# Two-layer transformer trunk: half-step feed-forwards, two mixers, cross-attention to a memory

A Trainium2 kernel in Tile, and a series of changes to it. Each change is traced through the code, then its result is given.

The kernel keeps the activations `x` in SBUF as eight feature blocks of [128, 256] and passes them through feed-forwards, mixers and cross-attentions. Weights stream from `wflat` into `wr`, and ScalarE with VectorE or GpSimd splits them into a rounded part `wh` and a remainder `wl`, so that `mm3` builds each product from three matmuls. The eight PSUM banks are divided over the tags "mm" (3), "s" (2), "t" (2) and "o" (1); PE is scheduled by hand in code order, and Tile derives the semaphores from the order in which accesses are traced. `finish_dt` adds an output block to `x` and writes its gain-scaled split into `parts` for the next phase. In the feed-forwards the norm factor is applied after the products, through the tile `rb` that `spread` writes.

## The inputs

The reference program's inputs, by name, type and shape:

~~~text
x: float32 [1, 256, 1024]
mem: float32 [1, 256, 1024]
ffn_norm: float32 [2, 2, 1024]
ffn_w_gate: float32 [2, 2, 1024, 2816]
ffn_w_up: float32 [2, 2, 1024, 2816]
ffn_w_down: float32 [2, 2, 2816, 1024]
mix_norm: float32 [2, 1024]
ab_w_in: float32 [1, 1024, 3072]
ab_w_out: float32 [1, 1024, 1024]
diff_q_norm: float32 [1, 64]
diff_k_norm: float32 [1, 64]
diff_lambda_q1: float32 [1, 64]
diff_lambda_k1: float32 [1, 64]
diff_lambda_q2: float32 [1, 64]
diff_lambda_k2: float32 [1, 64]
diff_subln: float32 [1, 128]
mla_w_dq: float32 [1, 1024, 512]
mla_q_norm: float32 [1, 512]
mla_w_uq: float32 [1, 512, 1536]
mla_w_dkv: float32 [1, 1024, 288]
mla_kv_norm: float32 [1, 256]
mla_w_ukv: float32 [1, 256, 2048]
mla_qk_norm_q: float32 [1, 96]
mla_qk_norm_k: float32 [1, 96]
mla_w_o: float32 [1, 1024, 1024]
xm_norm: float32 [2, 1024]
xm_mem_norm: float32 [2, 1024]
xm_w_q: float32 [2, 1024, 512]
xm_w_kv: float32 [2, 1024, 1024]
xm_q_norm: float32 [2, 128]
xm_k_norm: float32 [2, 128]
xm_w_o: float32 [2, 512, 1024]
~~~

## The kernel

This version passes the check below. Parts that the changes do not touch are left out, as marked.

~~~python
import math
from collections import defaultdict
from contextlib import ExitStack, contextmanager
import numpy as np
import concourse.bass as bass
import concourse.tile as tile
from concourse import mybir
from concourse._compat import with_exitstack
F32 = mybir.dt.float32
F32R = mybir.dt.float32r
I32 = mybir.dt.int32
AF = mybir.ActivationFunctionType
ALU = mybir.AluOpType
AX = mybir.AxisListType
PSUM = bass.MemoryType.PSUM
P = 128
S = 256
D = 1024
KT = D // P
DFF = 2816
FT = DFF // P
EPS = 1e-6
LAMBDA_INIT = 0.8 - 0.6 * math.exp(-0.3 * 0)
ROPE_THETA = 10000.0
FF_GROUPS = ((0, 8), (8, 8), (16, 6))
G_FFN, G_MIX, G_XM, G_MEM = 0, 32, 48, 64
G_XQ, G_XK, G_SUB, G_CQ, G_CKV, G_MQ, G_MK = 80, 82, 84, 85, 89, 91, 92
NG = 93
R_DQ, R_DK, R_LQ1, R_LK1, R_LQ2, R_LK2, R_MQ, R_MK = 0, 64, 128, 192, 256, 320, 384, 480
NR = 576
C_ID, C_CA, C_SA, C_CM, C_SM, C_TRI, C_MQ, C_MK = 0, 128, 256, 384, 448, 512, 640, 768
NC_ = 1024
SLOTS_FFN = (10, 22)
FIRST = ("gate", 0, 0, 0)
SPLIT = 256
SPLIT_MIX = 512
DSTEP = 512
POOL_OF = {}
LOOK = 2
RAW = 2
BANKS = {"mm": 3, "s": 2, "t": 2, "o": 1}
WTIME = 4.41
SLOTS_MLA = (29, 11)
AB_ORDER = ('ka', 'qa', 'vb', 'va', 'k0', 'k1', 'v0')
T_ORDER = (0, 1)
KRAW = True
PREADD = True
EST_X0 = {'scale': 3.59, 'rq': 1.14, 'psd': 1.46, 'sp': 2.8, 'p1': 4.06, 'p2': 0, 'o': 1.32, 'src': 8.83}
EST_X1 = {'scale': 2.31, 'rq': 1.14, 'psd': 1.46, 'sp': 2.8, 'p1': 3.39, 'p2': 0.0, 'o': 1.18, 'src': 8.83}
EST_AB = {'b': 1.33, 'va': 1.47, 'rot': 14.92, 'st1': 6.44, 'st2': 0.14, 'z': 1.55, 'sto': 2.4, 'src': 0.79, 'T': 0.74, 'sp': 3.0, 'pc': 8.7, 'pcT': 1.4, 'po': 4.35, 'oa': 8.7, 'srco': 1.25}
PRIO_MLA = [1, 2, 4.2, 3.9, 4.4, 2.3]
PRIO_AB = [1, 6.1, 4.1, 6.9, 6.9, 0.5]
EST_MLA = {'latd': 1.52, 'scale': 11.0, 'r': 1.8, 'kr': 4.06, 'pk': 2.4, 'pv': 1.23, 'v': 1.73, 'k': 6.43, 'kT': 0.9, 'q': 7.82, 'qT': 2.38, 'cs': 3.11, 'sp': 6.25, 'p1': 3.36, 'p2': 0.68, 'p3': 0.75, 'o': 0.58, 'src': 0.8}
MLA_ORDER = (('k', 0), ('kv', 0), ('kv', 1), ('q', 0), ('q', 1), ('k', 1), ('q', 2), ('q', 3), ('v', 0))
HL = 3
COLUMNS = 28
X_AT = (COLUMNS, 0) + 7 * (COLUMNS,)
W_COLUMNS = {"ka": 28, "qa": 28, "va": 28, "vb": 28, "memk0": 28, "memv0": 28, "memk1": 28, "memv1": 28,
             "uq": 28, "ukv": 28, "qb": 56, "kb": 56}
SLOTS_MIX = (29, 11)
MEM_AT = (2, 4, 6, 8)
def _cols(w, c0, c1):
    k = w.shape[0] // P
    return w[:, c0:c1].reshape(k, P, c1 - c0).transpose(1, 0, 2).reshape(P, k * (c1 - c0))
def _halves(w, c0):
    return np.concatenate([_cols(w, c0, c0 + P), _cols(w, c0 + P, c0 + 2 * P)], 1)
def _plan():
    plan = []
    def add(key, width, fn):
        plan.append((key, width, fn))
    def ffn(l, j):
        for f in range(FT // 2):
            for nm in ("gate", "up"):
                cut = _halves if (nm, l, j, f) != FIRST else lambda w, c0: _cols(w, c0, c0 + 256)
                add((nm, l, j, f), 2048,
                    lambda a, nm=nm, f=f, cut=cut: cut(a["ffn_w_" + nm][l, j], f * 256))
        for dp in range(4):
            for g0, gn in FF_GROUPS:
                add(("down", l, j, dp, g0), gn * 256,
                    lambda a, dp=dp, g0=g0, gn=gn: _cols(
                        a["ffn_w_down"][l, j][g0 * P:(g0 + gn) * P], dp * 256, dp * 256 + 256))
    def simple(key, name, i, n, width=256):
        for c in range(n):
            add((key, c), 2048, lambda a, c=c: _cols(a[name][i], c * width, c * width + width))
    def halves(key, name, i, n, o=0):
        for c in range(n):
            add((key, c), 2048, lambda a, c=c: _halves(a[name][i], o + c * 256))
    def memkv(l, kind, cs=(0, 1)):
        for c in cs:
            c0 = c * 256 + (512 if kind == "v" else 0)
            add((f"mem{kind}{l}", c), 2048, lambda a, c0=c0: _cols(a["xm_w_kv"][l], c0, c0 + 256))
    ffn(0, 0)
    for key, c0 in (("qb", 1536), ("kb", 2048), *((k, {"vb": 2560, "qa": 0, "ka": 512, "va": 1024}.get(k)) for k in AB_ORDER)):
        if c0 is None:
            memkv(0, key[0], (int(key[1]),))
            continue
# ... lines 97 to 110 left out
    def ukv(a, hf):
        w = a["mla_w_ukv"][0].reshape(256, 16, 2, 64)[:, hf * 8:hf * 8 + 8]
        return _cols(w.transpose(0, 2, 1, 3).reshape(256, 1024), 0, 1024)
    for kind, i in MLA_ORDER:
        if kind == "v":
            memkv(1, "v", (i,))
        elif kind == "k":
            add(("memk1", i), 2048, lambda a, i=i: _cols(a["xm_w_kv"][1], i * 256, i * 256 + 256))
        elif kind == "kv":
            add(("ukv", i), 2048, lambda a, i=i: ukv(a, i))
        else:
# ... lines 122 to 129 left out
def trunk_kernel(ctx, tc, wflat, xT_d, xtok_d, memT_d, memtok_d, gains_d, rows_d, cst_d, out_d):
    nc = tc.nc
    V, A, PE, G = nc.vector, nc.scalar, nc.tensor, nc.gpsimd
    wpool = ctx.enter_context(tc.tile_pool(name="w", bufs=1))
    cpool = ctx.enter_context(tc.tile_pool(name="c", bufs=1))
    apool = ctx.enter_context(tc.tile_pool(name="a", bufs=1))
    ppool = ctx.enter_context(tc.tile_pool(name="p", bufs=1, space=PSUM))
    uid = [0]
    def nm(s):
        uid[0] += 1
        return f"{s}_{uid[0]}"
    def T(tag, shape, bufs, dt=F32, pool=apool):
        return pool.tile(shape, dt, tag=tag, bufs=bufs, name=nm(tag))
    ar = {}
    @contextmanager
    def arena(n32, n32r):
        with tc.tile_pool(name=nm("ar"), bufs=1) as pool:
            ar["f"] = [pool.tile([P, 512], F32, name=nm("slotf")) for _ in range(n32)]
            ar["rows"] = pool.tile([P, n32r * 512 + 64], F32R, name=nm("slotr"))
            ar["r"] = [ar["rows"][:, COLUMNS + i * 512:COLUMNS + (i + 1) * 512] for i in range(n32r)]
            ar["own"] = {}
            yield
            assert not ar["own"]
    def alloc(key):
        t = ar[key].pop(0)
        ar["own"][id(t)] = (key, t)
        return t
    def al():
        return alloc("f")
    def alr():
        return alloc("r")
    def rel(*ts):
        for t in ts:
            key, t = ar["own"].pop(id(t))
            ar[key].append(t)
    def sm():
        return T("sm", [P, 16], 24)
    def sl():
        return T("sl", [P, 16], 24)
    def ps_(tag):
        return T(tag, [P, 512], BANKS[tag], pool=ppool)
    plan = [(k, w) for k, w, _ in _plan()]
    index = {k: i for i, (k, _) in enumerate(plan)}
    offs, o = [], 0
    for _, w in plan:
        offs.append(o)
        o += P * w
    loaded = {}
    issued = [0]
    def buffers(i):
        key, w = plan[i]
        small = w <= 256
        sfx, width = ("s", 256) if small else ("", 2048)
        raw = T("wr" + sfx, [P, width], 1 if small else RAW, F32, wpool)
        if small:
            return (raw, *(T(n + sfx, [P, width], 1, F32R, wpool) for n in ("wh", "wl")))
        o = W_COLUMNS.get(key[0], 0)
        return (raw, *(T(n, [P, width + 64], HL, F32R, wpool)[:, o:o + width] for n in ("wh", "wl")))
    def issue(i):
        raw, hi, lo = buffers(i)
        w = plan[i][1]
        name = plan[i][0][0] if isinstance(plan[i][0], tuple) else plan[i][0]
        step = SPLIT if name in ("gate", "up", "down") else SPLIT_MIX
        np_ = 0 if name in ("gate", "up", "down") else POOL_OF.get(name, 512)
        dstep = w if name in ("gate", "up", "down") else DSTEP
        src = wflat[offs[i]:offs[i] + P * w].rearrange("(p w) -> p w", p=P)
        for a in range(0, w, step):
            if a % dstep == 0:
                b = min(a + dstep, w)
                nc.sync.dma_start(raw[:, a:b], src[:, a:b])
            b = min(a + step, w)
            A.copy(hi[:, a:b], raw[:, a:b])
            e = G if a >= w - np_ else V
            e.tensor_tensor(out=lo[:, a:b], in0=raw[:, a:b], in1=hi[:, a:b].bitcast(F32), op=ALU.subtract)
        loaded[i] = (hi, lo)
    first = []
    pin = tc.keep_in_program_order
    def issue_part(i, h, n):
        if h == 0:
            first[:] = buffers(i)
            loaded[i] = tuple(first[1:])
            issued[0] = i + 1
        raw, hi, lo = first
        w = plan[i][1]
        a0, a1 = h * (w // n), (h + 1) * (w // n)
        nc.sync.dma_start(raw[:, a0:a1], wflat[offs[i]:offs[i] + P * w].rearrange("(p w) -> p w", p=P)[:, a0:a1])
        return lambda: split_part(raw, hi, lo, a0, a1)
    def split_part(raw, hi, lo, a0, a1):
        for a in range(a0, a1, SPLIT):
            pin(A.copy(hi[:, a:a + SPLIT], raw[:, a:a + SPLIT]))
            pin(V.tensor_tensor(out=lo[:, a:a + SPLIT], in0=raw[:, a:a + SPLIT],
                                in1=hi[:, a:a + SPLIT].bitcast(F32), op=ALU.subtract))
    def weight(key, n):
        i = index[key]
        while issued[0] <= min(i + LOOK, len(plan) - 1):
            issue(issued[0])
            issued[0] += 1
        hi, lo = loaded.pop(i)
        w = plan[i][1]
        return (hi[:, :w].rearrange("p (k n) -> p k n", n=n), lo[:, :w].rearrange("p (k n) -> p k n", n=n))
    def mm3(out, a, b, first, last, **kw):
        PE.matmul(out, a[0], b[0], start=first, stop=False, **kw)
        PE.matmul(out, a[0], b[1], start=False, stop=False, **kw)
        PE.matmul(out, a[1], b[0], start=False, stop=last, **kw)
        spend(3 * 0.109 * b[0].shape[-1] / 256)
    x = cpool.tile([P, KT, S], F32, name="x")
    gains = cpool.tile([P, 96], F32, name="gains")
    small = cpool.tile([P, 32], F32, name="small")
    nc.sync.dma_start(x[:, 0:2, :], xT_d[:, 0:2, :])
    A.preload_act_table_set("silu_and_others")
    cst = cpool.tile([P, 512], F32, name="cst")
    ident = cst[:, C_ID:C_ID + P]
    ones = cpool.tile([P, P], F32, name="ones")
    G.memset(ones, 1.0)
    nones = cpool.tile([P, P], F32, name="nones")
    G.memset(nones, -1.0)
    pw = ps_("o")
    for _ in range(13):
        PE.matmul(pw[:, 0:P], ones, ones, start=True, stop=True)
    mhalf = small[:, 0:8]
    G.memset(mhalf, -0.5)
    def gcol(c):
        return gains[:, c:c + 1]
    mq = cpool.tile([P, P], F32R, name="mq")
    mk = cpool.tile([P, S], F32R, name="mk")
    def mask(sp, t, b, n):
        w = P if t == 0 else S
        PE.matmul(sp.rearrange("p (a b) -> p a b", b=w)[:, :, w - 64:w], mq[b:b + n], mk[b:b + n, 0:512 * 64 // w],
                  start=True, stop=False, skip_group_check=True)
    tabs = {}
    ntri = cpool.tile([P, P], F32R, name="ntri")
    gqk, gsub, nlam, lam = small[:, 8:9], small[:, 9:10], small[:, 10:11], small[:, 12:16]
    def setup():
        rows_a, rows_b = al(), al()
        nc.sync.dma_start(rows_a[:, 0:384], rows_d[:, 0:384])
        nc.sync.dma_start(rows_b[:, 0:192], rows_d[:, 384:576])
        def rows(c0, w):
            return rows_a[:, c0:c0 + w] if c0 < 384 else rows_b[:, c0 - 384:c0 - 384 + w]
        for dst, c0, w in ((mq, C_MQ, P), (mk, C_MK, S), (ntri, C_TRI, P)):
            tmp = al()
            nc.sync.dma_start(tmp[:, :w], cst_d[:, c0:c0 + w])
            V.tensor_copy(dst, tmp[:, :w])
            rel(tmp)
        def rope_tables(name, c_cos, c_sin, r_gain, d):
            h = d // 2
            ta = cpool.tile([P, 2, d], F32, name=name + "a")
            tb = cpool.tile([P, 2, d], F32, name=name + "b")
            cs = cst[:, c_cos:c_cos + 2 * d].rearrange("p (t d) -> p t d", d=d)
            sn = cst[:, c_sin:c_sin + 2 * d].rearrange("p (t d) -> p t d", d=d)
            g = rows(r_gain, d).unsqueeze(1).to_broadcast([P, 2, d])
            G.tensor_tensor(out=ta, in0=cs, in1=g, op=ALU.mult)
            G.tensor_tensor(out=tb[:, :, 0:h], in0=sn[:, :, 0:h], in1=g[:, :, h:d], op=ALU.mult)
            G.tensor_tensor(out=tb[:, :, h:d], in0=sn[:, :, h:d], in1=g[:, :, 0:h], op=ALU.mult)
            return ta, tb
        tabs["dq"] = rope_tables("dq", C_CA, C_SA, R_DQ, 64)
        tabs["dk"] = rope_tables("dk", C_CA, C_SA, R_DK, 64)
        tabs["mq"] = rope_tables("mq", C_CM, C_SM, R_MQ + 64, 32)
        tabs["mk"] = rope_tables("mk", C_CM, C_SM, R_MK + 64, 32)
        V.memset(gqk, 1.0)
        V.tensor_tensor(out=gqk[0:64], in0=gcol(G_MQ)[0:64], in1=gcol(G_MK)[0:64], op=ALU.mult)
        V.tensor_scalar(out=gsub, in0=gcol(G_SUB), scalar1=1.0 - LAMBDA_INIT, scalar2=None, op0=ALU.mult)
        lt = al()
        V.tensor_tensor(out=lt[:, 0:64], in0=rows(R_LQ1, 64), in1=rows(R_LK1, 64), op=ALU.mult)
        V.tensor_tensor(out=lt[:, 64:128], in0=rows(R_LQ2, 64), in1=rows(R_LK2, 64), op=ALU.mult)
        V.tensor_reduce(out=lam[:, 0:2], in_=lt[:, 0:128].rearrange("p (a b) -> p a b", b=64), axis=AX.X, op=ALU.add)
        rel(lt, rows_a, rows_b)
    def lambda_of():
        pin(A.activation(lam[:, 2:4], lam[:, 0:2], AF.Exp))
        V.tensor_tensor(out=nlam, in0=lam[:, 3:4], in1=lam[:, 2:3], op=ALU.subtract)
        V.tensor_scalar(out=nlam, in0=nlam, scalar1=-LAMBDA_INIT, scalar2=None, op0=ALU.add)
# ... lines 300 to 305 left out
    INF = float("inf")
    def spend(n):
        od.cost += n
    def take(tag):
        ps = ps_(tag)
        i = min(range(len(od.bank[tag])), key=lambda i: od.bank[tag][i])
        od.bank[tag][i] = INF
        od.own[id(ps)] = (tag, i, ps)
        return ps
    def drop(ps, dur):
        tag, i, _ = od.own.pop(id(ps))
        od.pend.append((lambda t, tag=tag, i=i: od.bank[tag].__setitem__(i, t), dur))
    def signal(ev, dur):
        od.pend.append((lambda t, ev=ev: setattr(ev, "t", t), dur))
    def spawn(prio, gen):
        t = Order()
        t.gen, t.prio, t.seq = gen, prio, len(od.all)
        od.all.append(t)
        t.req = next(gen)
        t.ready = od.now + od.cost + t.req.get("lat", 0.0)
        od.live.append(t)
    def start_of(t):
        s = t.ready
        for k, v in t.req.items():
            if k == "after":
                for e in v:
                    s = max(s, INF if e.t is None else e.t)
            elif k == "w":
                s = max(s, weight_ready(v))
            elif k in od.bank and v:
                s = max(s, sorted(od.bank[k])[v - 1])
        return s
    def weight_ready(key):
        i = index[key]
        for j in range(len(od.wready), i + 1):
            free = od.wfree.get(j - HL, 0.0 if j - HL < od.w0 else INF)
            if free == INF:
                return INF
            od.wready.append(max(od.wready[j - 1], free) + WTIME)
        return od.wready[i]
    def run(first, tasks):
# ... lines 347 to 369 left out
        assert not od.own
    def rsqrt(v, n, dst=None):
        y = (dst or sm())[:, :n]
        G.tensor_tensor(out=y, in0=v, in1=mhalf[:, 0:n], op=ALU.pow)
        return y
    def colsum(items, get):
        ps = get("t")
        for c, blocks in enumerate(items):
            for k, b in enumerate(blocks):
                PE.matmul(ps[:, 2 * c:2 * c + 2], b, ones[:, 0:2], start=k == 0, stop=k == len(blocks) - 1)
                spend(0.22)
        return ps, ps[:, 0:2 * len(items):2]
    def split(hi, lo, src, g):
        return (A.activation(hi, src, AF.Identity, scale=g),
                V.scalar_tensor_tensor(out=lo, in0=src, scalar=g, in1=hi.bitcast(F32), op0=ALU.mult,
                                       op1=ALU.subtract))
    def split1(hi, lo, src):
        A.copy(hi, src)
        V.tensor_tensor(out=lo, in0=src, in1=hi.bitcast(F32), op=ALU.subtract)
    def rpair():
        return alr(), alr()
# ... lines 391 to 393 left out
    parts = [cpool.tile([P, KT * S + 64], F32R, name="x" + h) for h in "hl"]
    x_at = list(X_AT)
    def begin_phase():
        st.at = x_at.pop(0)
        st.nxt = [None] * KT
        st.acc = None
    def finish_dt(dt, gc, ps=None, factor=1.0):
        xd = x[:, dt, :]
        if ps is not None:
            with tc.high_priority():
                V.scalar_tensor_tensor(out=xd, in0=ps, scalar=factor, in1=xd, op0=ALU.mult, op1=ALU.add)
        if gc is None:
            nc.sync.dma_start(out_d[:, dt, :], xd)
            return
        h, l = (z[:, st.at + dt * S:st.at + dt * S + S] for z in parts)
        st.nxt[dt] = (h, l)
        if ps is None:
            return split(h, l, xd, gcol(gc + dt))
        with tc.high_priority():
            split(h, l, xd, gcol(gc + dt))
        def square(dst):
            A.activation(dst, xd, AF.Square)
        if st.acc is None:
            st.acc = T("acc", [P, S], 2)
            square(st.acc)
        else:
            sq = T("sq", [P, S], 2)
            square(sq)
            G.tensor_tensor(out=st.acc, in0=st.acc, in1=sq, op=ALU.add)
    def finish_phase(need_rb):
        st.xg = st.nxt
        acc = st.acc
        st.rs, st.var = sl()[:, 0:2], sl()[:, 0:2]
        st.rb = T("rb", [P, S], 1) if need_rb else None
        def norm(get=ps_):
            ps, cs = colsum([[acc[:, t * P:(t + 1) * P]] for t in range(2)], get)
            v = st.var
            with tc.high_priority():
                V.tensor_scalar(out=v, in0=cs, scalar1=1.0 / D, scalar2=EPS, op0=ALU.mult, op1=ALU.add)
                rsqrt(v, 2, st.rs)
            return ps
        st.todo = [norm] + ([spread] if need_rb else [])
    def spread(get=ps_):
        dg = al()
        with tc.high_priority():
            for t in range(2):
                V.tensor_scalar(out=dg[:, t * P:(t + 1) * P], in0=ident, scalar1=st.rs[:, t:t + 1],
                                scalar2=None, op0=ALU.mult)
        ps = get("t")
        PE.matmul(ps[:, 0:S], ones, dg[:, 0:S], start=True, stop=True)
        spend(0.43)
        A.copy(st.rb, ps[:, 0:S])
        rel(dg)
        return ps
    def tick(n=1):
        for _ in range(n):
            if st.todo:
                st.todo.pop(0)()
    def norm_task(ev):
        rs, rb = ev["rs"], ev["rb"]
        todo = list(st.todo)
        yield dict(t=1, lat=5.0)
        drop(todo[0](take), 0.6)
        signal(rs, 1.6)
        if len(todo) > 1:
            yield dict(t=1, after=[rs], lat=4.0)
            drop(todo[1](take), 0.8)
            signal(rb, 1.0)
    def latent_scale(cs, n, dim, var, extra=1.0):
        per = n // 2
        e = sm()[:, 0:2]
        V.tensor_scalar(out=e, in0=var, scalar1=EPS / extra ** 2, scalar2=None, op0=ALU.mult)
        v = sm()[:, :n]
        for t in range(2):
            V.tensor_scalar(out=v[:, t * per:(t + 1) * per], in0=cs[:, t * per:(t + 1) * per],
                            scalar1=1.0 / (dim * extra ** 2), scalar2=e[:, t:t + 1], op0=ALU.mult, op1=ALU.add)
        return rsqrt(v, n, sl())
    def fm_first(xg):
        w = weight(FIRST, P)
        ps = ps_("mm")
        for k in range(KT):
            for j in range(2):
                mm3(ps[:, j * S:(j + 1) * S], (w[0][:, k * 2 + j, :], w[1][:, k * 2 + j, :]),
                    xg[k], k == j == 0, k == KT - 1, skip_group_check=True)
        return ps
    EARLY = [(j, k) for j in range(2) for k in range(KT - 3)] + [(j, k) for k in range(KT - 3, KT) for j in range(2)]
    PLAIN = [(j, k) for j in range(2) for k in range(KT)]
    def fm(w, xg, between=None, order=PLAIN):
        ps = ps_("mm")
        for j, k in order:
            if (j, k) == (1, 0) and between:
                between()
            mm3(ps[:, j * S:(j + 1) * S], (w[0][:, j * KT + k, :], w[1][:, j * KT + k, :]),
                xg[k], j == k == 0 if order is EARLY else k == 0, k == KT - 1, skip_group_check=order is EARLY)
        return ps
    def fm_g(key, xg, order=PLAIN):
        yield dict(w=key, mm=1)
        w = weight(key, P)
        ps = take("mm")
        for i, (j, k) in enumerate(order):
            mm3(ps[:, j * S:(j + 1) * S], (w[0][:, j * KT + k, :], w[1][:, j * KT + k, :]),
                xg[k], j == k == 0 if order is EARLY else k == 0, k == KT - 1, skip_group_check=order is EARLY)
            if i % 4 == 3 and i < 2 * KT - 1:
                yield {}
        done(key)
        return ps
    def tm_g(key, xg):
        yield dict(w=key, mm=1)
        w = weight(key, 256)
        ps = take("mm")
        for t in range(2):
            for k in range(KT):
                a = tuple(z[:, t * P:(t + 1) * P] for z in xg[k])
                mm3(ps[:, t * S:(t + 1) * S], a, (w[0][:, k, :], w[1][:, k, :]), k == 0, k == KT - 1)
                if k % 4 == 3 and (t, k) != (1, KT - 1):
                    yield {}
        done(key)
        return ps
    def done(key):
        i = index[key]
        od.pend.append((lambda t: od.wfree.__setitem__(i, t), 0.0))
    def after(events, fn):
        yield dict(after=events)
        fn()
    def out_g(keyf, nchunk, groups, gc):
# ... lines 519 to 521 left out
        def part(dt, g):
            _, src, rows_ = groups[g]
            w = ws[dt // per]
            j = dt % per
            for i, k in enumerate(rows_):
                mm3(pss[dt][:, 0:S], (w[0][:, k, j * P:(j + 1) * P], w[1][:, k, j * P:(j + 1) * P]),
                    src[i], g == 0 and i == 0, g == len(groups) - 1 and i == len(rows_) - 1)
            if g == len(groups) - 1:
                left[dt // per] -= 1
                if not left[dt // per]:
                    done(keyf(dt // per))
                ps = pss.pop(dt)
                finish_dt(dt, gc, ps[:, 0:S])
                drop(ps, 0.8)
        nw = BANKS["mm"]
        for win in [tuple(range(nw))] + [(dt,) for dt in range(nw, KT)]:
            for g, (ev, _, _) in enumerate(groups):
                for dt in win:
                    yield dict(after=[ev], w=keyf(dt // per), mm=int(g == 0))
                    if dt // per not in ws:
                        ws[dt // per] = weight(keyf(dt // per), per * P)
                    if g == 0:
                        pss[dt] = take("mm")
                    part(dt, g)
    def ffn(l, j, gc, need_rb, mem=None):
        xg, rb = st.xg, st.rb
        rbb = rb.unsqueeze(1).to_broadcast([P, 2, S])
        hs, tiles = [], []
        ahead = None
        for f in range(FT // 2):
            pg = (fm_first(xg) if ("gate", l, j, f) == FIRST else
                  ahead or fm(weight(("gate", l, j, f), P), xg, order=PLAIN if f else EARLY))
            ahead = None
            if f == 0:
                if l == j == 0:
                    pu = fm(weight(("up", l, j, f), P), xg)
                    ahead = fm(weight(("gate", l, j, 1), P), xg, tick)
                    setup()
                else:
                    tick()
                    pu = fm(weight(("up", l, j, f), P), xg)
                    tick()
            t = al()
            V.tensor_tensor(out=t.rearrange("p (a b) -> p a b", b=S), in0=pg.rearrange("p (a b) -> p a b", b=S),
                            in1=rbb, op=ALU.mult)
            s = al()
            A.activation(s, t, AF.Silu)
            rel(t)
            if f:
                pu = fm(weight(("up", l, j, f), P), xg)
            u = al()
            V.tensor_tensor(out=u.rearrange("p (a b) -> p a b", b=S), in0=pu.rearrange("p (a b) -> p a b", b=S),
                            in1=rbb, op=ALU.mult)
            V.tensor_tensor(out=u, in0=u, in1=s, op=ALU.mult)
            hh, hl = rpair()
            split1(hh, hl, u)
            rel(u, s)
            tiles += [hh, hl]
            for q in range(2):
                hs.append((hh[:, q * S:(q + 1) * S], hl[:, q * S:(q + 1) * S]))
            if mem is not None and f in MEM_AT:
                mem_gain(mem, MEM_AT.index(f))
        begin_phase()
        for dp in range(4):
            pss = [ps_("mm"), ps_("mm")]
            for g0, gn in FF_GROUPS:
                w = weight(("down", l, j, dp, g0), 256)
                for q in range(2):
                    for i in range(gn):
                        k = g0 + i
                        mm3(pss[q][:, 0:S], (w[0][:, i, q * P:(q + 1) * P], w[1][:, i, q * P:(q + 1) * P]),
                            hs[k], k == 0, k == FT - 1)
            for q in range(2):
                finish_dt(dp * 2 + q, gc, pss[q][:, 0:S], 0.5)
        rel(*tiles)
        if gc is not None:
            finish_phase(need_rb)
    def softmax(sps, w, rq_cols, norm=True, rq=None):
        n = len(rq_cols)
        nb, sums = sm(), sm()
        V.tensor_reduce(out=nb[:, 0:n], in_=sps.rearrange("p (a b) -> p a b", b=w), axis=AX.X, op=ALU.max,
                        negate=True)
        if rq is not None:
            V.tensor_tensor(out=nb[:, 0:n], in0=nb[:, 0:n], in1=rq, op=ALU.mult)
        else:
# ... lines 607 to 609 left out
        for i, r in enumerate(rq_cols):
            A.activation(p[:, i * w:(i + 1) * w], sps[:, i * w:(i + 1) * w], AF.Exp, bias=nb[:, i:i + 1],
                         scale=r, accum_out=sums[:, i:i + 1])
        V.reciprocal(out=sums[:, 0:n], in_=sums[:, 0:n])
        if norm:
# ... lines 615 to 618 left out
    def transpose4(srcs, rows_=P):
        ps = take("t")
        for i, s in enumerate(srcs):
            PE.transpose(ps[0:rows_, i * P:(i + 1) * P], s, ident)
            spend(0.11)
        return ps
    def evac(dst, src, i):
        if i % 2:
            A.copy(dst, src)
        else:
            V.tensor_copy(dst, src)
    memstate = {}
    mem_rows = cpool.tile([P, 8 * 512], F32R, name="mem")
    mem_hl = [mem_rows[:, i * 512:(i + 1) * 512] for i in range(8)]
    memstate["rs"], msum = small[:, 16:18], small[:, 20:24]
    def mem_gain(l, q):
        raw = al()
        nc.sync.dma_start(raw.rearrange("p (a b) -> p a b", b=S), memT_d[:, 2 * q:2 * q + 2, :])
        h, lo = mem_hl[2 * q:2 * q + 2]
        if q == 0:
# ... lines 639 to 646 left out
        mt = al()
        nc.sync.dma_start(mt, memtok_d[:, q // 2, (q % 2) * 512:(q % 2 + 1) * 512])
        A.activation(mt, mt, AF.Square, accum_out=msum[:, q:q + 1])
        rel(mt)
        if q == 3:
            v = sm()[:, 0:2]
            V.tensor_reduce(out=v, in_=msum.rearrange("p (a b) -> p a b", b=2), axis=AX.X, op=ALU.add)
            V.tensor_scalar(out=v, in0=v, scalar1=1.0 / D, scalar2=EPS, op0=ALU.mult, op1=ALU.add)
            rsqrt(v, 2, memstate["rs"])
    def mem_k(l, c, events):
        ps = yield from tm_g((f"memk{l}", c), memstate["x"])
        rm = memstate["rs"]
        def norm():
            yield dict(after=events)
# ... lines 661 to 665 left out
            G.tensor_tensor(out=sq, in0=k, in1=k, op=ALU.mult)
            v = sm()[:, 0:4]
            V.tensor_reduce(out=v, in_=sq.rearrange("p (a b) -> p a b", b=P), axis=AX.X, op=ALU.add)
            V.tensor_scalar(out=v, in0=v, scalar1=1.0 / P, scalar2=EPS, op0=ALU.mult, op1=ALU.add)
            r = rsqrt(v, 4)
            k3 = k.rearrange("p (a b) -> p a b", b=P)
            V.tensor_tensor(out=k3, in0=k3, in1=r.unsqueeze(2).to_broadcast([P, 4, P]), op=ALU.mult)
# ... lines 673 to 681 left out
    def mem_v(l, c, vts, event, events):
        ps = yield from tm_g((f"memv{l}", c), memstate["x"])
        rm = memstate["rs"]
        for t in range(2):
            A.activation(vts[t][:, c * S:(c + 1) * S], ps[:, t * S:(t + 1) * S], AF.Identity,
                         scale=rm[:, t:t + 1])
        drop(ps, 1.2)
        signal(event, 1.2)
        done_v.add((f"memv{l}", c))
    def cross(l, gc):
        EST_X = (EST_X0, EST_X1)[l]
        xg = st.xg
        ev = defaultdict(Event)
        rm, rqs, qts, srcs = memstate["rs"], {}, {}, [[], []]
        vts = memstate.pop("v", None) or [al(), al()]
        def scale(c, sq):
            yield dict(t=1, lat=EST_X['scale'], after=[ev["rs"]])
            ps, cs = colsum([[sq[:, j * S + t * P:j * S + (t + 1) * P]] for t in range(2) for j in range(2)], take)
            rqs[c] = latent_scale(cs, 4, P, st.var, P ** -0.5)
            rel(sq)
            drop(ps, 0.8)
            signal(ev["rq", c], EST_X['rq'])
        def products():
            for c in range(2):
                ps = yield from fm_g((f"xq{l}", c), xg, PLAIN if c else EARLY)
                q = al()
                A.activation(q, ps, AF.Identity, scale=gcol(G_XQ + l))
                sq = al()
                A.activation(sq, ps, AF.Square)
                drop(ps, EST_X['psd'])
                qts[c] = q
# ... lines 713 to 782 left out
        def add_src(i, hh, hl):
            tiles.extend([hh, hl])
            srcs[i] += [(hh[:, j * S:(j + 1) * S], hl[:, j * S:(j + 1) * S]) for j in range(2)]
# ... lines 786 to 792 left out
                    def evac_b(key=key, c=c, ps=ps):
                        d = al()
                        V.scalar_tensor_tensor(out=d.rearrange("p (a b) -> p a b", b=S),
                                               in0=ps.rearrange("p (a b) -> p a b", b=S),
                                               scalar=0.125 if key == "qb" else 1.0,
                                               in1=rb.unsqueeze(1).to_broadcast([P, 2, S]),
                                               op0=ALU.mult, op1=ALU.mult)
                        bT[key][c] = d
                        drop(ps, 0.9)
                        signal(ev[key, c], EST_AB['b'])
# ... lines 803 to 848 left out
        def strict(z):
            dg = z.rearrange("p (a b) -> p a b", b=S)[:, :, 0:P]
            G.affine_select(out=dg, in_=dg, pattern=[[0, 2], [1, P]], compare_op=ALU.is_gt, fill=0.0,
                            base=0, channel_multiplier=-1)
# ... lines 853 to 909 left out
        def turn(key):
            qkT[key] = []
            for g in range(2):
                yield dict(t=1, after=[ev[key]])
                pt = transpose4([rot[key][t][:, (2 * g + j) * P:(2 * g + j + 1) * P]
                                 for j in range(2) for t in range(2)])
                d = al()
                evac(d, pt, g)
                qkT[key].append(d)
                drop(pt, 0.9)
                signal(ev[key + "T", g], EST_AB['T'])
            rel(*rot[key])
        def head(key, n, t0, t1):
            c0 = ((n // 2) % 2) * S
            b = (n % 2) * 64
            return qkT[key][n // 4][b:b + 64, c0 + t0:c0 + t1]
# ... lines 926 to 993 left out
        def turn_o(g):
            yield dict(t=1, after=[ev["oa", t] for t in range(2)])
            pt = transpose4([oa[t][:, (2 * g + j) * P:(2 * g + j + 1) * P] for j in range(2) for t in range(2)])
            hh, hl = rpair()
            split(hh, hl, pt, gsub)
            add_src(2 + g, hh, hl)
            drop(pt, 1.4)
            signal(ev["src", 2 + g], EST_AB['srco'])
# ... lines 1002 to 1008 left out
    def mixer_mla(gc):
# ... lines 1010 to 1016 left out
        def latent(key, gc0, ps):
            pairs, sqs = lat[key]
            hh, hl = lat_rows.pop(0), lat_rows.pop(0)
            for j in range(2):
                sl_ = slice(j * S, (j + 1) * S)
                split(hh[:, sl_], hl[:, sl_], ps[:, sl_], gcol(gc0 + j))
                pairs.append((hh[:, sl_], hl[:, sl_]))
            sq = al()
            A.activation(sq, ps, AF.Square)
            sqs.append(sq)
            drop(ps, EST_MLA['latd'])
# ... lines 1028 to 1111 left out
        def queries(n, t, ps):
# ... lines 1113 to 1122 left out
            V.tensor_reduce(out=v, in_=sq[:, 0:384].rearrange("p (a b) -> p a b", b=96), axis=AX.X, op=ALU.add)
            V.tensor_scalar(out=v, in0=v, scalar1=96 * EPS, scalar2=None, op0=ALU.add)
            rsqrt(v, 4, rqs[n][:, t * 4:(t + 1) * 4])
            qr = z[:, 0:384].rearrange("p (a b) -> p a b", b=96)[:, :, 64:96]
            tmp = al()
# ... lines 1128 to 1138 left out
        def products():
            ps = yield from fm_g("ckv", xg, EARLY)
            tc.keep_in_program_order(A.preload_act_table_set("natural_log_exp_and_others"))
            latent("ckv", G_CKV, ps)
            spawn(0, scale("ckv", 256))
            yield dict(w="kr", mm=1)
            w = weight("kr", 32)
            ps = take("mm")
            for k in range(KT):
                mm3(ps[0:32, 0:S], (w[0][:, k, :], w[1][:, k, :]), xg[k], k == 0, k == KT - 1)
            done("kr")
            krT = al()
# ... lines 1151 to 1153 left out
            for c in range(2):
                ps = yield from fm_g(("dq", c), xg)
                latent("cq", G_CQ + 2 * c, ps)
            spawn(0, scale("cq", 512))
# ... lines 1158 to 1162 left out
        def mem_product(c):
            yield from mem_k(1, c, [])
        def mem_values(c):
            if c == 0:
                memstate["v"] = [al(), al()]
            yield from mem_v(1, c, memstate["v"], Event(), [])
        def kv_product(hf):
            yield dict(w=("ukv", hf))
            w = weight(("ukv", hf), 1024)
            for t in range(2):
                yield dict(mm=2)
                pk, pv = take("mm"), take("mm")
                for pz, c0 in ((pk, 0), (pv, 512)):
                    for k in range(2):
# ... lines 1177 to 1182 left out
        def q_product(n):
            yield dict(w=("uq", n))
            w = weight(("uq", n), 384)
            for t in range(2):
                yield dict(mm=1)
                ps = take("mm")
                for k in range(4):
                    mm3(ps[:, 0:384], tuple(z[:, t * P:(t + 1) * P] for z in lat["cq"][0][k]),
                        (w[0][:, k, :], w[1][:, k, :]), k == 0, k == 3)
                spawn(0, queries(n, t, ps))
            done(("uq", n))
# ... lines 1194 to 1250 left out
            hh, hl = rpair()
            split1(hh, hl, po)
            tiles.extend([hh, hl])
            srcs[n] += [(hh[:, j * S:(j + 1) * S], hl[:, j * S:(j + 1) * S]) for j in range(2)]
            drop(po, 1.3)
            signal(ev["src", n], EST_MLA["src"])
            if c == 1:
                rel(*vt[hf], *kT[hf])
        run("ckv", [(0, norm_task(ev))] + [(PRIO_MLA[n], attend(n)) for n in range(4)]
            + [(PRIO_MLA[4 + hf], turn_k(hf)) for hf in range(2)] + [(9, products())])
        rel(kk["kr"], *tiles)
        finish_phase(False)
    ctx.enter_context(tc.manual_schedule(engines={mybir.EngineType.PE}))
    with arena(*SLOTS_FFN):
        begin_phase()
        for h in range(4):
            if h:
                nc.sync.dma_start(x[:, 2 * h:2 * h + 2, :], xT_d[:, 2 * h:2 * h + 2, :])
            split_w = issue_part(0, h, 4)
            if h == 0:
                nc.sync.dma_start(gains[:, 0:NG], gains_d)
            for dt in (2 * h, 2 * h + 1):
                for made in finish_dt(dt, G_FFN):
                    pin(made)
            split_w()
        for h in range(2):
            issue_part(1, h, 2)()
        st.xg = st.nxt
        st.rs, st.var, st.rb = sl()[:, 0:2], sl()[:, 0:2], T("rb", [P, S], 1)
        ss = sm()
        for q in range(4):
            xt = al()
            nc.sync.dma_start(xt, xtok_d[:, q // 2, (q % 2) * 512:(q % 2 + 1) * 512])
            A.activation(xt, xt, AF.Square, accum_out=ss[:, q:q + 1])
            rel(xt)
        nc.sync.dma_start(cst, cst_d[:, 0:512])
        V.tensor_reduce(out=st.var, in_=ss[:, 0:4].rearrange("p (a b) -> p a b", b=2), axis=AX.X, op=ALU.add)
        V.tensor_scalar(out=st.var, in0=st.var, scalar1=1.0 / D, scalar2=EPS, op0=ALU.mult, op1=ALU.add)
        rsqrt(st.var, 2, st.rs)
        st.todo = [spread]
        ffn(0, 0, G_MIX, True, 0)
    with arena(*SLOTS_MIX):
        mixer_ab(G_XM)
        cross(0, G_FFN + 8)
    with arena(*SLOTS_FFN):
        ffn(0, 1, G_FFN + 16, True)
        ffn(1, 0, G_MIX + 8, False, 1)
    with arena(*SLOTS_MLA):
        mixer_mla(G_XM + 8)
        cross(1, G_FFN + 24)
    with arena(*SLOTS_FFN):
        ffn(1, 1, None, False)
def _constants():
    c = np.zeros((P, NC_), np.float32)
    c[:, C_ID:C_ID + P] = np.eye(P)
    j, k = np.arange(P)[:, None], np.arange(P)[None, :]
    c[:, C_TRI:C_TRI + P] = np.where(j >= k, -1.0, 0.0)
# ... lines 1308 to 1319 left out
def _pack(a):
# ... lines 1321 to 1323 left out
    for _, w, fn in plan:
        flat[o:o + P * w].reshape(P, w)[...] = fn(a)
        o += P * w
    g = np.zeros((P, NG), np.float32)
    def put(c0, v):
        v = v.reshape(-1, P)
        g[:, c0:c0 + v.shape[0]] = v.T
# ... lines 1331 to 1345 left out
    def feat(m):
        return np.ascontiguousarray(m.reshape(S, KT, P).transpose(2, 1, 0))
    def tok(m):
        return np.ascontiguousarray(m.reshape(2, P, D).transpose(1, 0, 2))
    return {"wflat": flat, "xT": feat(a["x"][0]), "xtok": tok(a["x"][0]), "memT": feat(a["mem"][0]),
            "memtok": tok(a["mem"][0]), "gains": g, "rows": rows, "cst": _constants()}
def kernel(**inputs):
    import concourse.bacc as _bacc
# ... lines 1354 to 1356 left out
    args = [nc.dram_tensor(n, v.shape, mybir.dt.from_np(v.dtype), kind="ExternalInput").ap()
            for n, v in arrays.items()]
    out = nc.dram_tensor("out", (P, KT, S), F32, kind="ExternalOutput").ap()
    with tile.TileContext(nc) as tc:
        trunk_kernel(tc, *args, out)
    r = _run(nc, [arrays], core_ids=[0])
# ... lines 1363 to 1365 left out
~~~

## The check

Each version is built for the chip and then run in the instruction-level simulator with its race detector on. The run must end, and the outputs must be finite and agree with the reference within bounds. A version can fail by a data race (a PSUM bank conflict among them), a semaphore race, a deadlock, NaN or inf, wrong values, a read of memory that it has not written, or a refusal by the build. The simulator fills memory that was never written with NaN and refuses most reads of bytes that still belong to an earlier tile. Tile gives a tile its slot at its first write; tiles of one tag take their slots in the order in which the code first writes them, while other ready work may be reordered; a deadlock over slots is found when the kernel is built.

## Change 1, to the kernel above

~~~diff
--- before.py
+++ after.py
@@ -204,14 +204,13 @@
         loaded[i] = (hi, lo)
     first = []
     pin = tc.keep_in_program_order
-    def issue_part(i, h, n):
-        if h == 0:
+    def issue_part(i, a0, a1):
+        if a0 == 0:
             first[:] = buffers(i)
             loaded[i] = tuple(first[1:])
             issued[0] = i + 1
         raw, hi, lo = first
         w = plan[i][1]
-        a0, a1 = h * (w // n), (h + 1) * (w // n)
         nc.sync.dma_start(raw[:, a0:a1], wflat[offs[i]:offs[i] + P * w].rearrange("(p w) -> p w", p=P)[:, a0:a1])
         return lambda: split_part(raw, hi, lo, a0, a1)
     def split_part(raw, hi, lo, a0, a1):
@@ -235,7 +234,8 @@
     x = cpool.tile([P, KT, S], F32, name="x")
     gains = cpool.tile([P, 96], F32, name="gains")
     small = cpool.tile([P, 32], F32, name="small")
-    nc.sync.dma_start(x[:, 0:2, :], xT_d[:, 0:2, :])
+    nc.scalar.dma_start(gains[:, 0:NG], gains_d)
+    nc.sync.dma_start(x[:, 0:1, :], xT_d[:, 0:1, :])
     A.preload_act_table_set("silu_and_others")
     cst = cpool.tile([P, 512], F32, name="cst")
     ident = cst[:, C_ID:C_ID + P]
@@ -244,7 +244,7 @@
     nones = cpool.tile([P, P], F32, name="nones")
     G.memset(nones, -1.0)
     pw = ps_("o")
-    for _ in range(13):
+    for _ in range(10):
         PE.matmul(pw[:, 0:P], ones, ones, start=True, stop=True)
     mhalf = small[:, 0:8]
     G.memset(mhalf, -0.5)
@@ -261,6 +261,7 @@
     gqk, gsub, nlam, lam = small[:, 8:9], small[:, 9:10], small[:, 10:11], small[:, 12:16]
     def setup():
         rows_a, rows_b = al(), al()
+        nc.sync.dma_start(cst[:, P:512], cst_d[:, P:512])
         nc.sync.dma_start(rows_a[:, 0:384], rows_d[:, 0:384])
         nc.sync.dma_start(rows_b[:, 0:192], rows_d[:, 384:576])
         def rows(c0, w):
@@ -478,8 +479,8 @@
         return ps
     EARLY = [(j, k) for j in range(2) for k in range(KT - 3)] + [(j, k) for k in range(KT - 3, KT) for j in range(2)]
     PLAIN = [(j, k) for j in range(2) for k in range(KT)]
-    def fm(w, xg, between=None, order=PLAIN):
-        ps = ps_("mm")
+    def fm(w, xg, between=None, order=PLAIN, tag="mm"):
+        ps = ps_(tag)
         for j, k in order:
             if (j, k) == (1, 0) and between:
                 between()
@@ -543,20 +544,40 @@
                     if g == 0:
                         pss[dt] = take("mm")
                     part(dt, g)
+    def first_norm():
+        ss = sm()
+        for q in range(4):
+            xt = al()
+            nc.sync.dma_start(xt, xtok_d[:, q // 2, (q % 2) * 512:(q % 2 + 1) * 512])
+            A.activation(xt, xt, AF.Square, accum_out=ss[:, q:q + 1])
+            rel(xt)
+        nc.sync.dma_start(ident, cst_d[:, C_ID:C_ID + P])
+        with tc.high_priority():
+            V.tensor_reduce(out=st.var, in_=ss[:, 0:4].rearrange("p (a b) -> p a b", b=2), axis=AX.X, op=ALU.add)
+            V.tensor_scalar(out=st.var, in0=st.var, scalar1=1.0 / D, scalar2=EPS, op0=ALU.mult, op1=ALU.add)
+            rsqrt(st.var, 2, st.rs)
     def ffn(l, j, gc, need_rb, mem=None):
         xg, rb = st.xg, st.rb
         rbb = rb.unsqueeze(1).to_broadcast([P, 2, S])
         hs, tiles = [], []
         ahead = None
         for f in range(FT // 2):
-            pg = (fm_first(xg) if ("gate", l, j, f) == FIRST else
-                  ahead or fm(weight(("gate", l, j, f), P), xg, order=PLAIN if f else EARLY))
+            first_ = l == j == 0
+            pu = None
+            if ahead and f:
+                pg, pu = ahead
+            elif first_ and f == 0:
+                pg = fm_first(xg)
+            else:
+                pg = fm(weight(("gate", l, j, f), P), xg, order=PLAIN if f else EARLY,
+                        tag="s" if first_ and f == 2 else "mm")
             ahead = None
             if f == 0:
-                if l == j == 0:
+                if first_:
+                    first_norm()
                     pu = fm(weight(("up", l, j, f), P), xg)
-                    ahead = fm(weight(("gate", l, j, 1), P), xg, tick)
-                    setup()
+                    ahead = (fm(weight(("gate", l, j, 1), P), xg),
+                             fm(weight(("up", l, j, 1), P), xg, tick, tag="s"))
                 else:
                     tick()
                     pu = fm(weight(("up", l, j, f), P), xg)
@@ -567,8 +588,10 @@
             s = al()
             A.activation(s, t, AF.Silu)
             rel(t)
-            if f:
+            if pu is None:
                 pu = fm(weight(("up", l, j, f), P), xg)
+            if first_ and f == 3:
+                setup()
             u = al()
             V.tensor_tensor(out=u.rearrange("p (a b) -> p a b", b=S), in0=pu.rearrange("p (a b) -> p a b", b=S),
                             in1=rbb, op=ALU.mult)
@@ -1263,30 +1286,18 @@
     ctx.enter_context(tc.manual_schedule(engines={mybir.EngineType.PE}))
     with arena(*SLOTS_FFN):
         begin_phase()
-        for h in range(4):
-            if h:
-                nc.sync.dma_start(x[:, 2 * h:2 * h + 2, :], xT_d[:, 2 * h:2 * h + 2, :])
-            split_w = issue_part(0, h, 4)
-            if h == 0:
-                nc.sync.dma_start(gains[:, 0:NG], gains_d)
-            for dt in (2 * h, 2 * h + 1):
+        for k0, k1 in ((0, 1), (1, 2), (2, 4), (4, 6), (6, 8)):
+            if k0:
+                nc.sync.dma_start(x[:, k0:k1, :], xT_d[:, k0:k1, :])
+            split_w = issue_part(0, k0 * 256, k1 * 256)
+            for dt in range(k0, k1):
                 for made in finish_dt(dt, G_FFN):
                     pin(made)
             split_w()
         for h in range(2):
-            issue_part(1, h, 2)()
+            issue_part(1, h * 1024, (h + 1) * 1024)()
         st.xg = st.nxt
         st.rs, st.var, st.rb = sl()[:, 0:2], sl()[:, 0:2], T("rb", [P, S], 1)
-        ss = sm()
-        for q in range(4):
-            xt = al()
-            nc.sync.dma_start(xt, xtok_d[:, q // 2, (q % 2) * 512:(q % 2 + 1) * 512])
-            A.activation(xt, xt, AF.Square, accum_out=ss[:, q:q + 1])
-            rel(xt)
-        nc.sync.dma_start(cst, cst_d[:, 0:512])
-        V.tensor_reduce(out=st.var, in_=ss[:, 0:4].rearrange("p (a b) -> p a b", b=2), axis=AX.X, op=ALU.add)
-        V.tensor_scalar(out=st.var, in0=st.var, scalar1=1.0 / D, scalar2=EPS, op0=ALU.mult, op1=ALU.add)
-        rsqrt(st.var, 2, st.rs)
         st.todo = [spread]
         ffn(0, 0, G_MIX, True, 0)
     with arena(*SLOTS_MIX):
~~~

The change loads `x` and `cst` in different pieces and `gains` on the scalar queue, moves the first norm into `first_norm`, delays `setup` to the fourth feed-forward step, and computes the second step's gate and up products ahead. Two things are to be checked: whether every piece of `x`, `gains` and `cst` is written before its first reader, and whether the "mm" and "s" banks free up in PE order until `spread` writes `st.rb`.

`x[:, 0:1, :]` is loaded at the top, and the loop loads blocks 1, 2–3, 4–5 and 6–7, each before `for dt in range(k0, k1)` reads them. `nc.scalar.dma_start(gains[:, 0:NG], gains_d)` is traced ahead of every `gcol`. `first_norm` loads columns 0–127 of `cst`, which are `ident`, before `tick` runs; `setup` loads columns 128–511 before `rope_tables` slices them. All 8 blocks, 93 gains and 512 columns have a writer ahead of their readers.

Up to `spread`, PE fills three "mm" banks (`fm_first`, up 0, gate 1) and one "s" bank (up 1). `between()` calls `spread` inside up 1 at `(1, 0)`, on a "t" bank, with `st.rs` and `ident` already written. `A.copy(st.rb, ps[:, 0:S])` is therefore traced before the first `in1=rbb`.

Step 2's gate takes the second "s" bank. Its up product is the fourth "mm" request and waits for the reader of step 0's `pg`. That reader needs `st.rb`, whose matmul stands earlier in PE order, so no wait points forward.

Verdict: it passes the check.

Result: the version passed the check.

## Change 2, to the kernel above

~~~diff
--- before.py
+++ after.py
@@ -235,7 +235,8 @@
     x = cpool.tile([P, KT, S], F32, name="x")
     gains = cpool.tile([P, 96], F32, name="gains")
     small = cpool.tile([P, 32], F32, name="small")
-    nc.sync.dma_start(x[:, 0:2, :], xT_d[:, 0:2, :])
+    nc.scalar.dma_start(gains[:, 0:NG], gains_d)
+    nc.sync.dma_start(x[:, 0:1, :], xT_d[:, 0:1, :])
     A.preload_act_table_set("silu_and_others")
     cst = cpool.tile([P, 512], F32, name="cst")
     ident = cst[:, C_ID:C_ID + P]
~~~

The change adds a load of `gains` on the scalar queue at the start and narrows the first load of `x` from two feature blocks to one. Two things are to be checked: whether the two loads of `gains` are ordered with each other and with its readers, and whether every block `x[:, dt, :]` is written before `finish_dt` reads it.

The new `nc.scalar.dma_start(gains[:, 0:NG], gains_d)` and the old `nc.sync.dma_start(gains[:, 0:NG], gains_d)` under `if h == 0:` write the same 93 columns from the same source. Tile sees two writes of one tile and orders the second behind the first. Both are traced before the first `gcol(gc + dt)` in `finish_dt`, so this place holds.

`x` has `KT` = 8 blocks. The first load now covers `x[:, 0:1, :]`, which is block 0 alone. In the startup loop `if h:` skips the load for `h` = 0, and `h` = 1, 2 and 3 load blocks 2–3, 4–5 and 6–7. Seven blocks have a load; block 1, bytes 1024 to 2047 of every partition, has none.

Still at `h` = 0, `for dt in (2 * h, 2 * h + 1):` reaches `finish_dt(1, G_FFN)`. There `xd = x[:, dt, :]` is block 1, and `split` hands it to `A.activation(hi, src, AF.Identity, scale=g)`. ScalarE reads 256 columns that no instruction has written.

Verdict: it reads memory that it has not written, or goes out of bounds.

Result: the version read memory that it had not written, or went out of bounds.

~~~text
RuntimeError: Attempt to read data for sbuf tensor x_67 (id: 6) accessed memory that's uninitialized
~~~

## Change 3, on top of change 1

~~~diff
--- before.py
+++ after.py
@@ -1286,18 +1286,30 @@
     ctx.enter_context(tc.manual_schedule(engines={mybir.EngineType.PE}))
     with arena(*SLOTS_FFN):
         begin_phase()
-        for k0, k1 in ((0, 1), (1, 2), (2, 4), (4, 6), (6, 8)):
-            if k0:
-                nc.sync.dma_start(x[:, k0:k1, :], xT_d[:, k0:k1, :])
-            split_w = issue_part(0, k0 * 256, k1 * 256)
-            for dt in range(k0, k1):
+        for h in range(4):
+            if h:
+                nc.sync.dma_start(x[:, 2 * h:2 * h + 2, :], xT_d[:, 2 * h:2 * h + 2, :])
+            split_w = issue_part(0, h, 4)
+            if h == 0:
+                nc.sync.dma_start(gains[:, 0:NG], gains_d)
+            for dt in (2 * h, 2 * h + 1):
                 for made in finish_dt(dt, G_FFN):
                     pin(made)
             split_w()
         for h in range(2):
-            issue_part(1, h * 1024, (h + 1) * 1024)()
+            issue_part(1, h, 2)()
         st.xg = st.nxt
         st.rs, st.var, st.rb = sl()[:, 0:2], sl()[:, 0:2], T("rb", [P, S], 1)
+        ss = sm()
+        for q in range(4):
+            xt = al()
+            nc.sync.dma_start(xt, xtok_d[:, q // 2, (q % 2) * 512:(q % 2 + 1) * 512])
+            A.activation(xt, xt, AF.Square, accum_out=ss[:, q:q + 1])
+            rel(xt)
+        nc.sync.dma_start(cst, cst_d[:, 0:512])
+        V.tensor_reduce(out=st.var, in_=ss[:, 0:4].rearrange("p (a b) -> p a b", b=2), axis=AX.X, op=ALU.add)
+        V.tensor_scalar(out=st.var, in0=st.var, scalar1=1.0 / D, scalar2=EPS, op0=ALU.mult, op1=ALU.add)
+        rsqrt(st.var, 2, st.rs)
         st.todo = [spread]
         ffn(0, 0, G_MIX, True, 0)
     with arena(*SLOTS_MIX):
~~~

The change restores the four-step startup loop with `issue_part(0, h, 4)` and `issue_part(1, h, 2)`, and the inline startup norm, while `issue_part`, `first_norm` and the first load of `x` stay as they are. Two things are to be checked: whether the `issue_part` ranges load every column of `raw` that `split_part` reads, and whether each `x[:, dt, :]` is written before `finish_dt` reads it.

In the version it starts from, `issue_part(i, a0, a1)` takes column bounds. `issue_part(0, h, 4)` thus loads `raw` columns 0–3, 1–3, 2–3 and 3, four of 2048 in all. `split_part` walks `range(a0, a1, SPLIT)` and reads 256 columns from `a0`, so at `h` = 0 `A.copy` takes `raw[:, 0:256]`, of which columns 4–255 were never loaded. This is a fault, but `split_w()` stands after the `finish_dt` calls of the same step.

The first load of `x` is still `x[:, 0:1, :]`, block 0. The restored loop loads nothing at `h` = 0 and then blocks 2–3, 4–5 and 6–7. Block 1 has no load, yet `for dt in (2 * h, 2 * h + 1):` calls `finish_dt(1, G_FFN)` at `h` = 0.

`pin(made)` and the pins in `split_part` keep these ScalarE and VectorE instructions in code order, and the Trainium skill's page "TensorE: Matmul & The Clock Gate" gives both strict FIFO queues. The activation on `x[:, 1, :]` therefore precedes every copy from `raw`, and the unwritten block of `x` is read first.

Verdict: it reads memory that it has not written, or goes out of bounds.

Result: the version read memory that it had not written, or went out of bounds.

~~~text
RuntimeError: Attempt to read data for sbuf tensor x_67 (id: 6) accessed memory that's uninitialized
~~~

## Change 4, to the kernel above

~~~diff
--- before.py
+++ after.py
@@ -54,7 +54,8 @@
 MLA_ORDER = (('k', 0), ('kv', 0), ('kv', 1), ('q', 0), ('q', 1), ('k', 1), ('q', 2), ('q', 3), ('v', 0))
 HL = 3
 COLUMNS = 28
-X_AT = (COLUMNS, 0) + 7 * (COLUMNS,)
+X_AT = (COLUMNS + 1, 0, COLUMNS, COLUMNS - 1, COLUMNS - 2, COLUMNS, COLUMNS, COLUMNS + 2, 0)
+W_TURN = (1, 63, 0)
 W_COLUMNS = {"ka": 28, "qa": 28, "va": 28, "vb": 28, "memk0": 28, "memv0": 28, "memk1": 28, "memv1": 28,
              "uq": 28, "ukv": 28, "qb": 56, "kb": 56}
 SLOTS_MIX = (29, 11)
@@ -184,6 +185,8 @@
         if small:
             return (raw, *(T(n + sfx, [P, width], 1, F32R, wpool) for n in ("wh", "wl")))
         o = W_COLUMNS.get(key[0], 0)
+        if key[0] in ("gate", "up"):
+            o = W_TURN[i % HL]
         return (raw, *(T(n, [P, width + 64], HL, F32R, wpool)[:, o:o + width] for n in ("wh", "wl")))
     def issue(i):
         raw, hi, lo = buffers(i)
~~~

The change gives the phases new column offsets in `X_AT` and places gate and up weights in `wh` and `wl` at offsets that rotate through `W_TURN`. Two things are to be checked: whether each offset plus its width stays inside `parts`, `wh` and `wl`, and whether `finish_dt` writing at the new `st.at` overwrites no columns of the previous `xg` that are still to be read.

Each tile of `parts` has `KT * S + 64` = 2112 columns, and a phase uses 2048 from `st.at`; the largest entry, `COLUMNS + 2` = 30, ends at 2078. `X_AT` still has nine entries. `wh` and `wl` have `width + 64` = 2112 columns, and gate and up chunks at offsets 1, 63 and 0 end at 2049, 2111 and 2048. The splits and `weight` use the very slices that `buffers` returns. The Trainium skill's page "SBUF — State Buffer" requires a start at a multiple of the element size, here 4 bytes, which any column offset meets.

With 29 followed by 0, a new block overlays parts of two old ones, so every old read must be traced first. In `ffn` all products on `xg` stand before `begin_phase()`, and the down products read `hs`. In `out_g` the matmuls read `src[i]`, and `finish_dt` is called only after the last group, each group being gated by `after=[ev]` for its attention source, which is built from the products on `xg`. Tile holds each write to `parts` behind the earlier reads of the same columns.

Verdict: it passes the check.

Result: the version passed the check.

## Change 5, on top of change 1

~~~diff
--- before.py
+++ after.py
@@ -563,21 +563,15 @@
         ahead = None
         for f in range(FT // 2):
             first_ = l == j == 0
-            pu = None
-            if ahead and f:
-                pg, pu = ahead
-            elif first_ and f == 0:
-                pg = fm_first(xg)
-            else:
-                pg = fm(weight(("gate", l, j, f), P), xg, order=PLAIN if f else EARLY,
-                        tag="s" if first_ and f == 2 else "mm")
+            pg = (fm_first(xg) if ("gate", l, j, f) == FIRST else
+                  ahead or fm(weight(("gate", l, j, f), P), xg, order=PLAIN if f else EARLY,
+                              tag="s" if first_ and f == 2 else "mm"))
             ahead = None
             if f == 0:
                 if first_:
                     first_norm()
                     pu = fm(weight(("up", l, j, f), P), xg)
-                    ahead = (fm(weight(("gate", l, j, 1), P), xg),
-                             fm(weight(("up", l, j, 1), P), xg, tick, tag="s"))
+                    ahead = fm(weight(("gate", l, j, 1), P), xg)
                 else:
                     tick()
                     pu = fm(weight(("up", l, j, f), P), xg)
@@ -588,8 +582,8 @@
             s = al()
             A.activation(s, t, AF.Silu)
             rel(t)
-            if pu is None:
-                pu = fm(weight(("up", l, j, f), P), xg)
+            if f:
+                pu = fm(weight(("up", l, j, f), P), xg, *((tick, PLAIN, "s") if first_ and f == 1 else ()))
             if first_ and f == 3:
                 setup()
             u = al()
~~~

The change computes only the second step's gate product ahead, and moves its up product, with `tick` inside it, into that step's own iteration on tag "s". Two things are to be checked: whether `spread` writes `st.rb` before the first `tensor_tensor` that reads `rbb`, and whether each `pg` and `pu` finds a free "mm" or "s" bank in the order PE issues them.

`st.todo = [spread]` is set before `ffn(0, 0, G_MIX, True, 0)`, and in this phase `spread` runs only when `tick` is called. For `first_` the call at `f == 0` is gone, since `ahead = fm(weight(("gate", l, j, 1), P), xg)` passes no `between`. The one remaining `tick` on that path sits in the up product of `f == 1`. Before it, three instructions with `in1=rbb` are traced: step 0's product of `pg`, step 0's product of `pu`, and step 1's product of `pg`. Tile derives an ordering from accesses already traced, and `st.rb` has no writer among them. The first read waits for no copy into `rb`, while `A.copy(st.rb, ps[:, 0:S])` is ordered behind the reads.

The banks suffice: `fm_first`, up 0 and gate 1 take three "mm" banks, up 1 and gate 2 take two "s" banks, and up 2 reuses the bank of step 0's `pg`. Nothing there delays the reader until `spread` has run. VectorE multiplies step 0's gate product by an `rb` that holds nothing written.

Verdict: it reads memory that it has not written, or goes out of bounds.

Result: the version read memory that it had not written, or went out of bounds.

~~~text
RuntimeError: Attempt to read data for sbuf tensor rb_22_179 (id: 37) accessed memory that's uninitialized
~~~

## Change 6, on top of change 1

~~~diff
--- before.py
+++ after.py
@@ -244,7 +244,7 @@
     nones = cpool.tile([P, P], F32, name="nones")
     G.memset(nones, -1.0)
     pw = ps_("o")
-    for _ in range(10):
+    for _ in range(13):
         PE.matmul(pw[:, 0:P], ones, ones, start=True, stop=True)
     mhalf = small[:, 0:8]
     G.memset(mhalf, -0.5)
@@ -563,21 +563,15 @@
         ahead = None
         for f in range(FT // 2):
             first_ = l == j == 0
-            pu = None
-            if ahead and f:
-                pg, pu = ahead
-            elif first_ and f == 0:
-                pg = fm_first(xg)
-            else:
-                pg = fm(weight(("gate", l, j, f), P), xg, order=PLAIN if f else EARLY,
-                        tag="s" if first_ and f == 2 else "mm")
+            pg = (fm_first(xg) if ("gate", l, j, f) == FIRST else
+                  ahead or fm(weight(("gate", l, j, f), P), xg, order=PLAIN if f else EARLY,
+                              tag="s" if first_ and f == 2 else "mm"))
             ahead = None
             if f == 0:
                 if first_:
                     first_norm()
                     pu = fm(weight(("up", l, j, f), P), xg)
-                    ahead = (fm(weight(("gate", l, j, 1), P), xg),
-                             fm(weight(("up", l, j, 1), P), xg, tick, tag="s"))
+                    ahead = fm(weight(("gate", l, j, 1), P), xg)
                 else:
                     tick()
                     pu = fm(weight(("up", l, j, f), P), xg)
@@ -588,8 +582,8 @@
             s = al()
             A.activation(s, t, AF.Silu)
             rel(t)
-            if pu is None:
-                pu = fm(weight(("up", l, j, f), P), xg)
+            if f:
+                pu = fm(weight(("up", l, j, f), P), xg, *((tick, PLAIN, "s") if first_ and f == 1 else ()))
             if first_ and f == 3:
                 setup()
             u = al()
~~~

The change raises the warm-up matmuls from ten to thirteen, computes only the second step's gate product ahead, and moves its up product, with `tick` inside it, into that step's iteration on tag "s". Two things are to be checked: whether each `pg` and `pu` finds a free "mm" or "s" bank in PE order, and whether `st.rb` is written by `spread` before `rbb` is first read.

The thirteen warm-up matmuls all write `pw[:, 0:P]` in the one "o" bank, which takes nothing from the other tags. In PE order `fm_first`, up 0 and gate 1 occupy the three "mm" banks. Up 1 and gate 2 take the two "s" banks, and up 2 is the fourth "mm" request, served once VectorE has read step 0's `pg`. Every request finds a bank in the end, so PE does not deadlock.

`st.rb` has one writer in this phase, `A.copy(st.rb, ps[:, 0:S])` in `spread`, reached through `tick`. The only `tick` left on the `first_` path is the argument in `*((tick, PLAIN, "s") if first_ and f == 1 else ())`. Step 0 has by then been traced in full, with its two `in1=rbb` operands, and so has step 1's multiplication of `pg`.

Tile makes a reader wait for writes traced before it, and here there is none. Step 0's `V.tensor_tensor` starts as soon as `pg` is complete and takes its factor from an `rb` that no instruction has filled; the copy comes after it.

Verdict: it reads memory that it has not written, or goes out of bounds.

Result: the version read memory that it had not written, or went out of bounds.

~~~text
RuntimeError: Attempt to read data for sbuf tensor rb_22_182 (id: 37) accessed memory that's uninitialized
~~~
